# A change to a kernel

A Trainium2 kernel in Tile. Each change is traced through the code before it is run; then its result is given, and at the end why.

## The inputs

From the reference program:

~~~python
D_MODEL = 1024
BATCH = 1
SEQ = 512
DEPTH = 2
A_HEADS = 8
A_HEAD_DIM = 64
A_WIDTH = A_HEADS * A_HEAD_DIM
A_DECAY_LORA = 64
A_ICLR_LORA = 64
A_GATE_LORA = 128
A_PROJ = 3 * A_WIDTH + A_DECAY_LORA + A_ICLR_LORA + A_GATE_LORA
A_GN_EPS = 64e-5
B_HEADS = 4
B_QK_DIM = 128
B_V_DIM = 256
B_QK_WIDTH = B_HEADS * B_QK_DIM
B_V_WIDTH = B_HEADS * B_V_DIM
B_CHUNK = 128
B_ROPE_BASE = 10000.0
B_GN_EPS = 1e-5
C_WIDTH = 512
C_GROUP = 16
C_GROUPS = C_WIDTH // C_GROUP
C_STATE = 64
C_DT_MIN = 1e-3
C_DT_MAX = 1e-1
PROJ_TOTAL = A_PROJ + 2 * B_QK_WIDTH + 2 * B_V_WIDTH + C_WIDTH + 3 * D_MODEL
PROJ_SPLITS = (A_PROJ,
               A_PROJ + B_QK_WIDTH,
               A_PROJ + 2 * B_QK_WIDTH,
               A_PROJ + 2 * B_QK_WIDTH + B_V_WIDTH,
               A_PROJ + 2 * B_QK_WIDTH + 2 * B_V_WIDTH,
               A_PROJ + 2 * B_QK_WIDTH + 2 * B_V_WIDTH + C_WIDTH)
BRANCH_ROWS = A_WIDTH + B_V_WIDTH + C_WIDTH
D_FF = 4 * D_MODEL
LN_EPS = 1e-5
~~~

The reference program's inputs, by name, type and shape:

~~~text
x: float32 [1, 512, 1024]
w_in: float32 [2, 1024, 8448]
b_gate: float32 [2, 3072]
a_shift: float32 [2, 1792]
a_w0: float32 [2, 512]
a_w2: float32 [2, 64, 512]
a_a0: float32 [2, 512]
a_a2: float32 [2, 64, 512]
a_g2: float32 [2, 128, 512]
a_kk: float32 [2, 8, 64]
a_ka: float32 [2, 8, 64]
a_rk: float32 [2, 8, 64]
a_lnx_g: float32 [2, 8, 64]
a_lnx_b: float32 [2, 8, 64]
c_lam_re: float32 [2, 32, 64]
c_lam_im: float32 [2, 32, 64]
c_log_dt: float32 [2, 32]
c_b_re: float32 [2, 32, 64, 16]
c_b_im: float32 [2, 32, 64, 16]
c_c_re: float32 [2, 32, 16, 64]
c_c_im: float32 [2, 32, 16, 64]
c_d: float32 [2, 32, 16]
c_w_glu: float32 [2, 512, 512]
c_b_glu: float32 [2, 512]
w_branch: float32 [2, 2048, 1024]
w_out: float32 [2, 1024, 1024]
ln1_g: float32 [2, 1024]
ln1_b: float32 [2, 1024]
w_ff1: float32 [2, 1024, 4096]
w_ff2: float32 [2, 4096, 1024]
ln2_g: float32 [2, 1024]
ln2_b: float32 [2, 1024]
~~~

## The kernel

This version passes the check below. Parts that the changes do not touch are left out, as marked.

~~~python
import math
from contextlib import ExitStack, contextmanager
import numpy as np
import concourse.bacc as bacc
import concourse.bass as bass
import concourse.tile as tile
from concourse import mybir
from concourse.bass_utils import run_bass_kernel_spmd
F32 = mybir.dt.float32
F32R = mybir.dt.float32r
AF = mybir.ActivationFunctionType
ALU = mybir.AluOpType
# ... lines 13 to 18 left out
T = 512
# ... lines 20 to 65 left out
class Hybrid:
    def __init__(self, ctx, tc, a, dbg=None):
        self.tc, self.nc, self.a = tc, tc.nc, a
        self.dbg = dbg or {}
        E = ctx.enter_context
        pool = lambda name, **k: E(tc.tile_pool(name=name, bufs=1, **k))
# ... lines 72 to 76 left out
        self.ps = pool("psum", space=PSUM)
        nc = self.nc
        self.K = self.cp.tile([128, K_TL0], F32, name="kconst")
        nc.sync.dma_start(out=self.K, in_=a["kconst"][:, 0:K_TL0])
        self.ident = self.K[:, K_ID:K_ID + 128]
        self.bias = self.cp.tile([128, 4], F32, name="biases")
        for i, v in enumerate((LN_EPS, 64e-5, math.pi / 2, 0.0)):
            nc.gpsimd.memset(self.bias[:, i:i + 1], v)
        self.xscr = self.dram.tile([T, D], F32, name="xscr")
        self.n = self.nb = 0
        self.queued = {}
    def nm(self, s):
        self.n += 1
        return f"{s}_{self.n}"
    def tap(self, name, ap):
# ... lines 92 to 100 stand in the diff
        return self.sp.tile(shape, dt, tag=tag, bufs=bufs, name=self.nm(tag))
    def wblk(self, src, a_, b_, extra=None):
        nc = self.nc
        with self.ahead(-2000000):
            raw = self.wp.tile([128, a_, b_], F32, tag="raw", bufs=3, name=self.nm("raw"))
            nc.sync.dma_start(out=raw, in_=src)
            pool = extra or self.wp
            wh = pool.tile([128, a_, b_], F32R, tag="wh", bufs=2 if extra else 3, name=self.nm("wh"))
            nc.scalar.copy(out=wh, in_=raw)
            wl = pool.tile([128, a_, b_], F32R, tag="wl", bufs=2 if extra else 3, name=self.nm("wl"))
            nc.vector.tensor_tensor(wl, raw, wh.bitcast(F32), op=SUB)
        return wh, wl
    @contextmanager
    def ahead(self, base):
        tc = self.tc
        keep, tc.cur_priority = tc.cur_priority, base + self.queued.get(base, 0)
        yield
        self.queued[base] = tc.cur_priority - base
        tc.cur_priority = keep
# ... lines 120 to 124 left out
    def split(self, hi, lo, src, scale=None):
        nc = self.nc
        if scale is None:
            nc.scalar.copy(out=hi, in_=src)
# ... lines 129 to 132 left out
    def proj(self, c0, n, consume):
        w = self.a["w_in"][self.l].rearrange("(k p) c -> p k c", p=128)
        for i in range(n):
            wh, wl = self.wblk(w[:, :, c0 + 128 * i:c0 + 128 * (i + 1)], 8, 128)
            ps = self.gps()
            for k in range(8):
                self.mm3(ps, wh[:, k, :], wl[:, k, :], self.xh[:, k, :], self.xl[:, k, :], k == 0, k == 7)
            with self.ahead(-1000000):
# ... lines 141 to 144 left out
    def put_xT(self, t, x):
        nc = self.nc
        for g in range(2):
            ps = self.mps().rearrange("p (k c) -> p k c", k=4)
# ... lines 149 to 172 left out
    def reduce_angle(self, pool, th, shape, tag):
        V = self.nc.vector
        n = pool.tile(shape, F32, name=self.nm(tag + "n"), tag=tag + "n")
        V.tensor_scalar(n, th, 1.0 / TWO_PI, MAGIC, op0=MUL, op1=ADD)
        V.tensor_scalar(n, n, MAGIC, None, op0=SUB)
        for c in (6.28125, 0.0019350051879882812, TWO_PI - 6.28125 - 0.0019350051879882812):
            V.scalar_tensor_tensor(th, n, -c, th, op0=MUL, op1=ADD)
    def exp(self, pool, out, x, shape, tag):
        V = self.nc.vector
        n = pool.tile(shape, F32, name=self.nm(tag + "n"), tag=tag + "n")
        r = pool.tile(shape, F32, name=self.nm(tag + "r"), tag=tag + "r")
        e = pool.tile(shape, mybir.dt.int32, name=self.nm(tag + "e"), tag=tag + "e")
        V.tensor_scalar(r, x, -87.0, 88.0, op0=ALU.max, op1=ALU.min)
        V.tensor_scalar(n, r, 1.0 / math.log(2.0), MAGIC, op0=MUL, op1=ADD)
        V.tensor_scalar(n, n, MAGIC, None, op0=SUB)
# ... lines 188 to 194 left out
        V.scalar_tensor_tensor(out, n, 1.0, e.bitcast(F32), op0=ADD, op1=MUL)
# ... lines 196 to 201 left out
    def s5_setup(self, pool, keep):
        nc, par = self.nc, self.par
        V = nc.vector
        self.cw = keep.tile([128, 1024], F32, tag="cw", name=self.nm("cw"))
# ... lines 206 to 208 left out
        k = lambda tag, dt=F32: keep.tile([128, 16], dt, tag="s1" + tag, name=self.nm("s1" + tag))
# ... lines 210 to 219 left out
        V.scalar_tensor_tensor(fl, fh.bitcast(F32), 6.28125, th, op0=MUL, op1=SUB)
# ... lines 221 to 223 left out
    def s5_weights(self, pool):
# ... lines 225 to 230 left out
        V = nc.vector
        self.exp(pool, dt, ldt, [128, 256], "s2")
        V.tensor_tensor(mag, lr, dt, op=MUL)
        self.exp(pool, mag, mag, [128, 256], "s2")
        V.tensor_tensor(th, li, dt, op=MUL)
# ... lines 236 to 239 left out
        V.tensor_tensor(c, c, mag, op=MUL)
        V.tensor_scalar(c, c, 1.0, None, op0=SUB)
        V.tensor_tensor(s, s, mag, op=MUL)
        V.tensor_tensor(den, lr, lr, op=MUL)
        V.tensor_tensor(dt, li, li, op=MUL)
        V.tensor_tensor(den, den, dt, op=ADD)
        V.reciprocal(den, den)
        V.tensor_tensor(fre, c, lr, op=MUL)
        V.tensor_tensor(dt, s, li, op=MUL)
        V.tensor_tensor(fre, fre, dt, op=ADD)
        V.tensor_tensor(fre, fre, den, op=MUL)
        V.tensor_tensor(fim, s, lr, op=MUL)
        V.tensor_tensor(dt, c, li, op=MUL)
        V.tensor_tensor(fim, fim, dt, op=SUB)
        V.tensor_tensor(fim, fim, den, op=MUL)
# ... lines 255 to 257 left out
        for part in range(2):
            for m in range(4):
# ... lines 260 to 264 left out
                o2 = t2[:, 128 * m:128 * (m + 1)].rearrange("p (g s) -> p g s", g=2)
                V.tensor_tensor(o1, bre if part == 0 else bim, fr, op=MUL)
                V.tensor_tensor(o2, bim if part == 0 else bre, fi, op=MUL)
# ... lines 268 to 274 left out
    def s5_u(self, pool):
# ... lines 276 to 278 left out
        def consume(i, ps):
            u = pool.tile([128, T], F32, tag="u", bufs=4, name=self.nm("u"))
            nc.scalar.copy(out=u, in_=ps)
            uh = pool.tile([128, T], F32R, tag="uh", bufs=1, name=self.nm("uh"))
            ul = pool.tile([128, T], F32R, tag="ul", bufs=1, name=self.nm("ul"))
            nc.scalar.copy(out=uh, in_=u)
# ... lines 285 to 291 left out
    def s5_main(self, pool):
        nc, par = self.nc, self.par
        V, G = nc.vector, nc.gpsimd
        iota = self.K[:, K_IOTA:K_IOTA + T]
        page = lambda tag, bufs=1, dt=F32: pool.tile([128, T], dt, tag=tag, bufs=bufs, name=self.nm(tag))
        self.yg = [None] * 4
        for m in range(4):
            ws = pool.tile([128, 2, 4, 128], F32R, tag="cws", bufs=2, name=self.nm("cws"))
            us = pool.tile([128, 4, T], F32R, tag="cus", bufs=2, name=self.nm("cus"))
            for st in range(4):
                r = slice(32 * st, 32 * st + 32)
                nc.gpsimd.dma_start(out=us[r], in_=self.ust[m, st // 2].rearrange("(j r) t -> r j t", r=32))
# ... lines 304 to 310 stand in the diff
                q, a_ = page("cq", 2), page("ca", 2)
                V.tensor_scalar(q, iota, sc(self.s5f), MAGIC, op0=MUL, op1=ADD)
                V.tensor_scalar(a_, iota, sc(self.s5fh), None, op0=MUL)
                V.scalar_tensor_tensor(q, q, MAGIC, a_, op0=SUB, op1=SUB)
                V.scalar_tensor_tensor(q, iota, sc(self.s5nfl), q, op0=MUL, op1=ADD)
                V.tensor_scalar(q, q, 0.4999999, -0.4999999, op0=ALU.min, op1=ALU.max)
                s, c = a_, page("cc", 2)
                self.sincos(s, c, q, sign=-1.0)
                bre, bim = self.mps(), self.mps()
                for part, b in ((0, bre), (1, bim)):
                    nc.tensor.matmul(b, lhsT=ws[:, part, j, :], rhs=us[:, j, :], start=True, stop=True)
                t1, t2, t3, t4 = page("c1", 2), page("c2", 2), page("c3", 2), page("c4", 2)
# ... lines 323 to 328 left out
                zr, zi = page("czr"), page("czi")
# ... lines 330 to 332 left out
                xr, xi, t5, t6 = page("c1", 2), page("c3", 2), page("c2", 2), page("c4", 2)
# ... lines 334 to 339 left out
                for part, x_, first in ((0, xr, True), (512, xi, False)):
                    nc.tensor.matmul(yps[32 * j:32 * j + 32, :], lhsT=self.cw[:, part + 32 * pr:part + 32 * pr + 32],
                                     rhs=x_, start=first, stop=not first, tile_position=(0, 32 * j))
            y, g1, g2 = self.u[m], page("cg1"), page("cg2")
            V.tensor_tensor(y, y, yps, op=ADD)
# ... lines 345 to 352 left out
        yh = pool.tile([128, 4, T], F32R, tag="cus", bufs=2, name=self.nm("cyh"))
        yl = pool.tile([128, 4, T], F32R, tag="cus", bufs=2, name=self.nm("cyl"))
        yh, yl = ([t[:, m, :] for m in range(4)] for t in (yh, yl))
        for m in range(4):
            self.split(yh[m], yl[m], self.yg[m])
        w = self.a["c_w_glu"][self.l].rearrange("(k p) c -> p k c", p=128)
        self.ycs = self.dram.tile([4, 128, T], F32, name=self.nm("ycs"))
        for m in range(4):
# ... lines 361 to 365 left out
                ps = self.mps()
                for k in range(4):
                    self.mm3(ps, wh[:, k, :], wl[:, k, :], yh[k], yl[k], k == 0, k == 3)
                g1 = page("cg1")
# ... lines 370 to 377 left out
    def interleave(*parts):
        parts = list(parts)
        while parts:
            for g in list(parts):
                if next(g, 0) == 0:
                    parts.remove(g)
    def a_proj(self, pool):
        nc, par = self.nc, self.par
# ... lines 386 to 389 left out
        def consume(i, ps):
            t = pool.tile([128, T], F32, tag="az%d" % max(0, i - 11), bufs=1, name=self.nm("az"))
# ... lines 392 to 403 left out
                self.zg = t
        self.proj(0, 14, consume)
    def a_setup(self, pool):
        nc, par = self.nc, self.par
        self.w2a2 = pool.tile([128, T], F32, tag="w2a2", name=self.nm("w2a2"))
        nc.sync.dma_start(out=self.w2a2[0:64], in_=self.a["a_w2"][self.l])
        nc.sync.dma_start(out=self.w2a2[64:128], in_=self.a["a_a2"][self.l])
        self.g2 = pool.tile([128, T], F32, tag="g2", name=self.nm("g2"))
        nc.sync.dma_start(out=self.g2, in_=self.a["a_g2"][self.l])
        self.hw0 = self.small([128, 8], "hw0", 1)
        nc.scalar.mul(out=self.hw0, in_=par[:, P_W0:P_W0 + 8], mul=0.5)
# ... lines 415 to 428 stand in the diff
        I64 = self.K[:, K_I64:K_I64 + 64]
        r, k, v = page("ar"), page("ak"), page("av")
        for i, t in enumerate((r, k, v)):
            nc.sync.dma_start(out=t, in_=self.zs[4 * i + p])
        RAV = page("RAV", 1, (128, 8, 192))
        BK = page("BK", 1, (128, 8, 128))
        A_ = (slice(64, 128), slice(128, 192))
        Vc = (slice(128, 192), slice(64, 128))
        Bc = (slice(0, 64), slice(64, 128))
        Kc = (slice(64, 128), slice(0, 64))
        for h in range(2):
            nc.sync.dma_start(out=RAV[H[h], :, Vc[h]], in_=c64(self.zs[8 + p][H[h], :]))
        ld, cs, a, Pi = page("ald"), page("acs"), page("aa"), page("aPi")
        ps = self.mps()
        PE.matmul(ps, lhsT=self.w2a2[0:64, 128 * p:128 * p + 128], rhs=self.zwa[0:64, :], start=True, stop=True)
        S.activation(ld, ps, AF.Tanh, scale=0.5, bias=self.hw0[:, p:p + 1])
        V.tensor_scalar(ld, ld, -0.5 * EH, -0.5 * EH, op0=MUL, op1=ADD)
        ps = self.mps()
        PE.matmul(ps, lhsT=self.w2a2[64:128, 128 * p:128 * p + 128], rhs=self.zwa[64:128, :], start=True, stop=True)
        S.activation(a, ps, AF.Tanh, scale=0.5, bias=self.hw0[:, 4 + p:5 + p])
        V.tensor_scalar(a, a, 0.5, 0.5, op0=MUL, op1=ADD)
        V.tensor_tensor_scan(cs, self.K[:, K_RST:K_RST + T], ld, 0.0, op0=MUL, op1=ADD)
        V.tensor_tensor(ld, cs, ld, op=SUB)
        S.activation(ld, ld, AF.Exp)
        S.activation(Pi, cs, AF.Exp, scale=-1.0)
        P_ = cs
        S.activation(P_, cs, AF.Exp)
# ... lines 456 to 458 left out
        kk, m = page("asq"), page("ao")
        S.activation(kk, k, AF.Square, scale=col(P_KK))
        ps = self.mps()
        PE.matmul(ps, lhsT=self.K[:, K_BO:K_BO + 128], rhs=kk, start=True, stop=True)
        V.tensor_scalar(kk, ps, 1e-24, None, op0=ALU.max)
        S.activation(kk, kk, AF.Sqrt)
        V.reciprocal(kk, kk)
        V.scalar_tensor_tensor(kk, k, col(P_KK), kk, op0=MUL, op1=MUL)
        V.tensor_scalar(m, a, col(P_KA), self.oka[:, p:p + 1], op0=MUL, op1=ADD)
        V.tensor_tensor(k, k, m, op=MUL)
        V.tensor_tensor(a, kk, a, op=MUL)
        V.scalar_tensor_tensor(m, r, col(P_RK), k, op0=MUL, op1=MUL)
        ps = self.mps()
        PE.matmul(ps, lhsT=self.K[:, K_BO:K_BO + 128], rhs=m, start=True, stop=True)
        V.tensor_tensor(v, ps, v, op=MUL)
# ... lines 474 to 476 left out
        RT = kept("RT", (128, 8, 64))
        S.copy(out=RT, in_=RAV[:, :, 0:64])
        for h in range(2):
            V.scalar_tensor_tensor(RAV[H[h], :, A_[h]], c64(kk)[H[h]], -1.0, c64(ld)[H[h]], op0=MUL, op1=MUL)
            V.tensor_tensor(BK[H[h], :, Bc[h]], c64(a)[H[h]], c64(Pi)[H[h]], op=MUL)
            V.tensor_tensor(BK[H[h], :, Kc[h]], c64(k)[H[h]], c64(Pi)[H[h]], op=MUL)
        yield
        AB = kept("AB", (128, 2, 8, 128))
        AA = page("AA", 1, (128, 2, 8, 64))
        for h in range(2):
            for g in range(2):
                ps = self.mps().rearrange("p (c n) -> p c n", c=4)
                for i in range(4):
                    c = 4 * g + i
                    rhs = RAV[H[h], c, :].rearrange("p (s i) -> p s i", i=64)
                    rhs = rhs[:, 0:2, :] if h == 0 else rhs[:, 0:3:2, :]
                    PE.matmul(ps[:, i, :].rearrange("p (s i) -> p s i", i=64), lhsT=BK[H[h], c, :], rhs=rhs,
                              start=True, stop=True)
                for o, dst in ((0, AB[:, h, 4 * g:4 * g + 4, 0:64]), (64, AA[:, h, 4 * g:4 * g + 4, :])):
                    V.tensor_tensor(dst, ps[:, :, o:o + 64],
                                    self.K[:, K_MA + o:K_MA + o + 64].unsqueeze(1).to_broadcast([128, 4, 64]), op=MUL)
        for h in range(2):
            ps = self.mps().rearrange("p (c n) -> p c n", c=8)
            for c in range(8):
                PE.transpose(ps[:, c, :], BK[H[h], c, :], I64[H[h], :])
            S.copy(out=AB[:, h, :, 64:128], in_=ps)
        yield
        nsc = self.dram.tile([16, 64, 64], F32, name=self.nm("nsc"))
        for h in range(2):
            nc.sync.dma_start(out=nsc[8 * h:8 * h + 8].rearrange("c j i -> j c i"), in_=AA[H[h], h])
# ... lines 507 to 525 stand in the diff
        G = nc.gpsimd
        page = lambda tag, bufs=1, shape=(128, T): pool.tile(list(shape), F32, tag=tag, bufs=bufs, name=self.nm(tag))
        nsc = self.ah[p]["nsc"]
        tsc = self.dram.tile([16, 2, 32, 32], F32, name=self.nm("tsc"))
        NL = page("NL", 1, (128, 32, 32))
        TL = page("TL", 1, (128, 8, 32))
        tmp = page("TLt", 1, (128, 8, 32))
        for b in range(2):
            for q in range(4):
                nc.sync.dma_start(out=NL[32 * q + 16 * b:32 * q + 16 * b + 16],
                                  in_=nsc[:, 32 * b:32 * b + 32, 32 * b:32 * b + 32])
        nc.sync.dma_start(out=TL, in_=self.a["kconst"][:, K_TL0:K_TL0 + 256].rearrange("p (c r) -> p c r", r=32))
        for s in range(31):
            n = 31 - s
            G.tensor_tensor(tmp[:, :, 0:n], NL[:, s:s + 1, s + 1:32].to_broadcast([128, 8, n]),
                              TL[:, :, s:s + 1].to_broadcast([128, 8, n]), op=MUL)
            G.tensor_tensor(TL[:, :, s + 1:32], TL[:, :, s + 1:32], tmp[:, :, 0:n], op=ADD)
        for b in range(2):
            for q in range(4):
# ... lines 545 to 551 stand in the diff
        col = lambda b: par[:, b + p:b + p + 1]
        H = (slice(0, 64), slice(64, 128))
        I64 = self.K[:, K_I64:K_I64 + 64]
        tsc, AJ, AB, AVX, RT, vb, pc = (self.ah[p][n] for n in ("tsc", "AJ", "AB", "AVX", "RT", "vb", "pc"))
        v = page("avb")
        nc.sync.dma_start(out=v, in_=vb)
        Pt = page("Pt", 1, (128, 8, 64))
        T1 = Y = page("T1", 1, (128, 8, 32))
        for h in range(2):
            V.memset(Pt[64 * h + 32:64 * h + 64, :, 0:32], 0.0)
            for b in range(2):
                nc.sync.dma_start(out=Pt[64 * h + 32 * b:64 * h + 32 * b + 32, :, 32 * b:32 * b + 32],
# ... lines 564 to 570 stand in the diff
                PE.matmul(ps[b1, c, :], lhsT=AJ[b0, c, :], rhs=T1[b0, c, :], start=True, stop=True,
                          tile_position=(64 * h, 64 * h + 32))
# ... lines 573 to 579 stand in the diff
                PE.matmul(ps[b0, c, :], lhsT=Y[b1, c, :], rhs=Pt[b1, c, 32:64], start=True, stop=True,
                          tile_position=(64 * h + 32, 64 * h))
        for h in range(2):
            b0 = slice(64 * h, 64 * h + 32)
# ... lines 584 to 603 stand in the diff
                              start=True, stop=True)
# ... lines 605 to 624 stand in the diff
                    V.tensor_scalar(nst[H[h], h], ps[H[h], 0:64], pc[H[h], c:c + 1], None, op0=MUL)
                st = nst
# ... lines 627 to 633 stand in the diff
        V.tensor_tensor(oc, po, mean.unsqueeze(2).to_broadcast([128, 8, 64]), op=SUB)
        S.activation(o2, oc, AF.Square)
        V.tensor_reduce(out=rstd, in_=o2, op=ADD, axis=AX.X)
# ... lines 637 to 655 stand in the diff
        cos, sin = self.K[:, K_COS:K_COS + T], self.K[:, K_SIN:K_SIN + T]
        qk = []
        def rope(i, ps):
            o = pool.tile([128, T], F32, tag="bq", bufs=3, name=self.nm("bq"))
            sw = pool.tile([128, T], F32, tag="bsw", bufs=1, name=self.nm("bsw"))
            V.tensor_tensor(o, ps, cos, op=MUL)
            V.tensor_tensor(sw[64:128], ps[0:64], sin[0:64], op=MUL)
            V.tensor_tensor(sw[0:64], ps[64:128], sin[64:128], op=MUL)
            V.tensor_tensor(o, o, sw, op=ADD)
            qk.append(o)
        self.proj(C_Q + 128 * h, 1, rope)
        self.proj(C_K + 128 * h, 1, rope)
        q, k = qk
        v = pool.tile([128, 4, 256], F32, tag="bv", bufs=1, name=self.nm("bv"))
        ws = [self.wblk(w[:, 4 * i:4 * i + 4, C_V + 256 * h:C_V + 256 * h + 256], 4, 256) for i in range(2)]
        for t in range(4):
            ps = self.gps()[:, 0:256]
            for kk in range(8):
                wh, wl = ws[kk // 4]
                s = slice(128 * t, 128 * t + 128)
                xh, xl = self.xh[:, kk, s], self.xl[:, kk, s]
                self.mm3(ps, xh, xl, wh[:, kk % 4, :], wl[:, kk % 4, :], kk == 0, kk == 7)
            S.copy(out=v[:, t, :], in_=ps)
# ... lines 679 to 685 stand in the diff
            V.scalar_tensor_tensor(t[:, 0:128], ps[:, 0:128], kd, self.K[:, K_MB:K_MB + 128], op0=MUL, op1=MUL)
            if jc < 3:
                S.activation(t[:, 128:n], ps[:, 128:n], AF.Copy, scale=kd)
            sT.append(t)
        on = pool.tile([128, 4, 256], F32, tag="bon", bufs=1, name=self.nm("bon"))
# ... lines 691 to 697 stand in the diff
                ic = 2 * half + i
                for jc in range(ic + 1):
                    o = 128 * (ic - jc)
                    PE.matmul(po[:, i, :], lhsT=sT[jc][:, o:o + 128], rhs=v[:, jc, :], start=jc == 0, stop=jc == ic)
                V.bn_stats(st[:, i, :], po[:, i, :])
                V.bn_aggr(mv[:, i, :], st[:, i, :])
            hs = slice(2 * half, 2 * half + 2)
            rs, nb = self.small([128, 2], "brs"), self.small([128, 2], "bnb")
            V.tensor_tensor(rs, mv[:, :, 1], g2[:, hs], op=MUL)
            S.activation(rs, rs, AF.Sqrt, bias=self.bias[:, 0:1])
            V.reciprocal(rs, rs)
            V.tensor_tensor(rs, rs, g1[:, hs], op=MUL)
            V.scalar_tensor_tensor(nb, mv[:, :, 0], -1.0, rs, op0=MUL, op1=MUL)
            for i in range(2):
# ... lines 712 to 724 stand in the diff
            nc.sync.dma_start(out=self.ybs[2 * h + i], in_=g)
            self.tap("yb%d" % (2 * h + i), g)
    def gates(self, pool):
        nc = self.nc
        hb = self.small([128, 24], "hbg", 1)
        nc.scalar.mul(out=hb, in_=self.par[:, P_BGATE:P_BGATE + 24], mul=0.5)
        self.gs = self.dram.tile([24, 128, T], F32, name=self.nm("gs"))
        def consume(i, ps):
            th = pool.tile([128, T], F32, tag="bg", bufs=3, name=self.nm("gth"))
# ... lines 734 to 740 stand in the diff
        wb = self.a["w_branch"][self.l]
        acc = [page("mg", 8) for _ in range(8)]
        order = ((2, 1536, 4, self.ycs), (1, 512, 8, self.ybs), (0, 0, 4, self.yas))
        for n, (br, row, nk, ysrc) in enumerate(order):
            yh, yl = [], []
# ... lines 746 to 753 stand in the diff
            blk = {}
            for i in range(8):
                th = page("gth", 3)
                nc.sync.dma_start(out=th, in_=self.gs[8 * br + i])
                f = i * 128 // bc
                if f not in blk:
                    blk[f] = self.wblk(w[:, :, bc * f:bc * (f + 1)], nk, bc)
                wh, wl = blk[f]
                s = slice(i * 128 % bc, i * 128 % bc + 128)
                ps = self.gps()
                for k in range(nk):
                    self.mm3(ps, wh[:, k, s], wl[:, k, s], yh[k], yl[k], k == 0, k == nk - 1)
                if n == 0:
                    V.scalar_tensor_tensor(acc[i], th, 1.0, ps, op0=ADD, op1=MUL)
                else:
# ... lines 769 to 781 stand in the diff
        for n in range(2):
            ws = []
            for i in range(4):
                self.nb += 1
                ws.append(self.wblk(w[:, 2 * i:2 * i + 2, 512 * n:512 * n + 512], 2, 512, extra if self.nb % 5 > 2 else None))
            for t in range(4):
                ps = self.gps()
                s = slice(128 * t, 128 * t + 128)
                for k in range(8):
                    wh, wl = ws[k // 2]
                    self.mm3(ps, xh[k][:, s], xl[k][:, s], wh[:, k % 2, :], wl[:, k % 2, :], k == 0, k == 7)
                sink(n, t, ps)
    def layer(self, l):
        tc, nc, a = self.tc, self.nc, self.a
        V, S = nc.vector, nc.scalar
        self.l = l
        src = a["x"] if l == 0 else self.xscr
        if l == 0:
            with tc.tile_pool(name="xin", bufs=1) as xin:
                self.new_xT()
                for t in range(4):
                    x = xin.tile([128, D], F32, tag="xin", bufs=4, name=self.nm("xin"))
                    nc.sync.dma_start(out=x, in_=src[128 * t:128 * t + 128])
                    self.put_xT(t, x)
        self.par = self.xp.tile([128, P_CRE], F32, tag="par", name=self.nm("par"))
        nc.sync.dma_start(out=self.par, in_=a["pack"][l, :, 0:P_CRE])
        self.ybs = self.dram.tile([8, 128, T], F32, name=self.nm("ybs"))
# ... lines 809 to 816 stand in the diff
                        with P("cset", "left") as cs:
                            self.s5_weights(cs)
# ... lines 819 to 833 stand in the diff
                        self.a_inv(ak, 1)
                        self.interleave(post(0), prep(2))
# ... lines 836 to 850 stand in the diff
                        nc.sync.dma_start(out=xr[t], in_=src[128 * t:128 * t + 128])
                    y = [row("yb") for _ in range(4)]
                    def sink(n, t, ps):
                        s = slice(512 * n, 512 * n + 512)
                        V.scalar_tensor_tensor(y[t][:, s], xr[t][:, s], ALPHA, ps, op0=MUL, op1=ADD)
                    self.token_major(a["w_out"][l].rearrange("(k p) c -> p k c", p=128), mh, ml, sink, w2p)
            self.new_xT()
            x1 = []
            for t in range(4):
                x1.append(row("xr"))
                self.layer_norm(y[t], x1[t], G1, B1)
                self.put_xT(t, x1[t])
                self.tap("x1_%d" % t, x1[t])
            G2, B2 = self.ln_gb(post, a["ln2_g"], a["ln2_b"])
# ... lines 865 to 867 left out
            with P("ff", "right") as fp:
                for c in range(4):
                    hh, hl = [], []
                    for i in range(8):
                        o = 1024 * c + 128 * i
                        wh, wl = self.wblk(w1[:, :, o:o + 128], 8, 128)
                        ps = self.gps()
                        for k in range(8):
                            self.mm3(ps, wh[:, k, :], wl[:, k, :], self.xh[:, k, :], self.xl[:, k, :], k == 0, k == 7)
                        r = fp.tile([128, T], F32, tag="fr", bufs=2, name=self.nm("fr"))
                        S.activation(r, ps, AF.Relu)
                        hh.append(fp.tile([128, T], F32R, tag="hh", bufs=16, name=self.nm("hh")))
                        hl.append(fp.tile([128, T], F32R, tag="hl", bufs=16, name=self.nm("hl")))
# ... lines 881 to 900 left out
def build(tc, a, dbg=None, layers=L):
    with ExitStack() as ctx:
# ... lines 903 to 905 left out
def layout(i):
    f = {k: np.ascontiguousarray(v) for k, v in i.items()}
    tiles = lambda v: v.reshape(L, -1, 128).transpose(0, 2, 1)
    pair = lambda v: v.reshape(L, 16, 128).transpose(0, 2, 1)
    pack = np.zeros((L, 128, NPAR), np.float32)
    for at, n in ((P_MU, "a_shift"), (P_W0, "a_w0"), (P_A0, "a_a0"), (P_KK, "a_kk"), (P_KA, "a_ka"), (P_RK, "a_rk"),
                  (P_LG, "a_lnx_g"), (P_LB, "a_lnx_b"), (P_CD, "c_d"), (P_BGLU, "c_b_glu"), (P_BGATE, "b_gate")):
        v = tiles(f[n].reshape(L, -1))
        pack[:, :, at:at + v.shape[2]] = v
# ... lines 915 to 917 left out
    for at, n in ((P_CRE, "c_c_re"), (P_CIM, "c_c_im")):
# ... lines 919 to 924 left out
    for at, v in ((Q_LR, f["c_lam_re"]), (Q_LI, f["c_lam_im"]),
                  (Q_LDT, np.broadcast_to(f["c_log_dt"][:, :, None], (L, 32, 64)))):
        v = np.broadcast_to(v.reshape(L, 4, 8, 1, 64), (L, 4, 8, 16, 64)).transpose(0, 2, 3, 1, 4)
        cp[:, :, at:at + 256] = v.reshape(L, 128, 256)
    for at, n in ((Q_BRE, "c_b_re"), (Q_BIM, "c_b_im")):
# ... lines 930 to 939 left out
def kernel(**inputs):
    nc = bacc.Bacc("TRN2", target_bir_lowering=False, num_devices=1)
    arrays, aps = {}, {}
    for n, v in layout(inputs).items():
        arrays["in_" + n] = v
        aps[n] = nc.dram_tensor("in_" + n, v.shape, mybir.dt.from_np(v.dtype), kind="ExternalInput").ap()
# ... lines 946 to 950 left out
~~~

## The check

Each version is built for the chip and then run in the instruction-level simulator with its race detector on. The run must end, and the outputs must be finite and agree with the reference within bounds. A version can fail by a data race, a semaphore race, a deadlock, NaN or inf, wrong values, a read of memory that it has not written, or a refusal by the build. The simulator fills memory that was never written with NaN and refuses most reads of bytes that still belong to an earlier tile. Tile gives a tile its slot at its first write; tiles of one tag take their slots in the order in which the code first writes them, while other ready work may be reordered; a deadlock over slots is found when the kernel is built. The race detector takes semaphore waits and drains, with what follows from them, as order. Queue order serves between TensorE's matmuls and transposes, except in the row-tile case below; on another engine it does not order a compute instruction's write after an earlier compute instruction's read, whatever the distance. It also counts as data races, when nothing orders them, two engines on one PSUM bank and 32-partition quadrant, reads included; two matmuls from different row tiles of one tiling mode into one bank and quadrant; and two Pool instructions in which different Q7 cores both read or both write the same 16 partitions, the cores being counted from each operand's start partition. A wait on an engine's compute instruction covers its earlier compute instructions. Most reads of SBUF or PSUM bytes last written under another tensor's name are refused, padding included.

## Change 1, to the kernel above

~~~diff
--- before.py
+++ after.py
@@ -92,9 +92,9 @@
         if name in self.dbg:
             self.nc.sync.dma_start(out=self.dbg[name], in_=ap)
     def gps(self):
-        return self.ps.tile([128, 512], F32, tag="g", bufs=3, name=self.nm("g"))
+        return self.ps.tile([128, 512], F32, tag="g", bufs=2, name=self.nm("g"))
     def mps(self):
-        return self.ps.tile([128, 512], F32, tag="m", bufs=3, name=self.nm("m"))
+        return self.ps.tile([128, 512], F32, tag="m", bufs=4, name=self.nm("m"))
     def bps(self):
         return self.ps.tile([128, 512], F32, tag="b", bufs=2, name=self.nm("b"))
     def small(self, shape, tag, bufs=3, dt=F32):
@@ -304,7 +304,7 @@
                 for part in range(2):
                     nc.gpsimd.dma_start(out=ws[r, part], in_=self.wst[st % 2, part, :, 128 * m:128 * m + 128]
                                         .rearrange("(j r) s -> r j s", r=32))
-            yps = self.bps()
+            yps = self.mps()
             for j in range(4):
                 pr = 4 * m + j
                 sc = lambda t: t[:, pr:pr + 1]
@@ -415,14 +415,14 @@
         self.oka = self.small([128, 4], "oka", 1)
         nc.vector.tensor_scalar(self.oka, par[:, P_KA:P_KA + 4], -1.0, 1.0, op0=MUL, op1=ADD)
         self.yas = self.dram.tile([4, 128, T], F32, name=self.nm("yas"))
-        self.sbd = [pool.tile([128, 2, 64], F32, tag="sbd%d" % i, name=self.nm("sbd")) for i in range(2)]
+        self.sbd = [pool.tile([128, 2, 64], F32, tag="sbd%d" % i, name=self.nm("sbd")) for i in range(4)]
         for s in self.sbd:
             nc.gpsimd.memset(s, 0.0)
     def a_prep(self, pool, keep, p):
         nc, par = self.nc, self.par
         V, G, S, PE = nc.vector, nc.gpsimd, nc.scalar, nc.tensor
         page = lambda tag, bufs=1, shape=(128, T): pool.tile(list(shape), F32, tag=tag, bufs=bufs, name=self.nm(tag))
-        kept = lambda tag, shape: keep.tile(list(shape), F32, tag=tag, bufs=2, name=self.nm(tag))
+        kept = lambda tag, shape: keep.tile(list(shape), F32, tag=tag + str(p % 3), bufs=1, name=self.nm(tag))
         col = lambda b: par[:, b + p:b + p + 1]
         c64 = lambda t: t.rearrange("p (c i) -> p c i", i=64)
         H = (slice(0, 64), slice(64, 128))
@@ -507,19 +507,18 @@
         AJ = kept("AJ", (128, 8, 32))
         for h in range(2):
             S.copy(out=AJ[64 * h:64 * h + 32], in_=AA[64 * h:64 * h + 32, h, :, 32:64])
-        AVX = kept("AVX", (128, 2, 8, 128))
+        AVX = kept("AVX", (128, 3, 8, 64))
         for h in range(2):
             ps = self.mps().rearrange("p (c n) -> p c n", c=8)
             for c in range(8):
                 PE.transpose(ps[:, c, :], RAV[H[h], c, 64:192], I64[H[h], :])
-            S.copy(out=AVX[:, h, :, 0:64], in_=ps)
+            S.copy(out=AVX[:, h], in_=ps)
         ps = self.mps().rearrange("p (c n) -> p c n", c=8)
         for c in range(8):
             for h in range(2):
                 o = H[1 - h]
-                PE.matmul(ps[H[h], c, :], lhsT=AA[o, h, c, :], rhs=AVX[o, h, c, 0:64], start=True, stop=True)
-        for h in range(2):
-            S.copy(out=AVX[H[h], h, :, 64:128], in_=ps[H[h]])
+                PE.matmul(ps[H[h], c, :], lhsT=AA[o, h, c, :], rhs=AVX[o, h, c, :], start=True, stop=True)
+        S.copy(out=AVX[:, 2], in_=ps)
         self.ah[p] = dict(nsc=nsc, AJ=AJ, AB=AB, AVX=AVX, RT=RT, vb=vb, pc=pc)
     def a_inv(self, pool, p):
         nc = self.nc
@@ -545,7 +544,7 @@
                 nc.sync.dma_start(out=tsc[:, b, 8 * q:8 * q + 8, :],
                                   in_=TL[32 * q + 16 * b:32 * q + 16 * b + 16])
         self.ah[p]["tsc"] = tsc
-    def a_post(self, pool, p):
+    def a_post(self, pool, p, bank):
         nc, par = self.nc, self.par
         V, G, S, PE = nc.vector, nc.gpsimd, nc.scalar, nc.tensor
         page = lambda tag, bufs=1, shape=(128, T): pool.tile(list(shape), F32, tag=tag, bufs=bufs, name=self.nm(tag))
@@ -564,7 +563,7 @@
                                   in_=tsc[8 * h:8 * h + 8, b].rearrange("c j r -> j c r"))
         for h in range(2):
             V.transpose(T1[64 * h:64 * h + 32], Pt[64 * h:64 * h + 32, :, 0:32])
-        ps = self.bps().rearrange("p (c n) -> p c n", c=16)
+        ps = bank().rearrange("p (c n) -> p c n", c=16)
         for c in range(8):
             for h in range(2):
                 b0, b1 = slice(64 * h, 64 * h + 32), slice(64 * h + 32, 64 * h + 64)
@@ -573,7 +572,7 @@
         for h in range(2):
             b1 = slice(64 * h + 32, 64 * h + 64)
             V.tensor_copy(Y[b1], ps[b1, 0:8, :])
-        ps = self.bps().rearrange("p (c n) -> p c n", c=16)
+        ps = bank().rearrange("p (c n) -> p c n", c=16)
         for c in range(8):
             for h in range(2):
                 b0, b1 = slice(64 * h, 64 * h + 32), slice(64 * h + 32, 64 * h + 64)
@@ -584,20 +583,20 @@
             V.tensor_copy(Pt[b0, :, 32:64], ps[b0, 0:8, :])
         yield
         WM = page("WM", 1, (128, 8, 64))
-        GM = page("GM", 1, (128, 8, 128))
+        GM = page("GM", 2, (128, 8, 128))
         for g in range(2):
             cs4 = slice(4 * g, 4 * g + 4)
-            ps = self.bps().rearrange("p (c n) -> p c n", c=4)
+            ps = bank().rearrange("p (c n) -> p c n", c=4)
             for i in range(4):
                 for h in range(2):
-                    PE.matmul(ps[H[h], i, :], lhsT=Pt[H[h], 4 * g + i, :], rhs=AVX[H[h], h, 4 * g + i, :],
-                              start=True, stop=True)
+                    PE.matmul(ps[H[h], i, :].rearrange("p (s i) -> p s i", i=64), lhsT=Pt[H[h], 4 * g + i, :],
+                              rhs=AVX[H[h], h:3:2 - h, 4 * g + i, :], start=True, stop=True)
             S.copy(out=WM[:, cs4, :], in_=ps[:, :, 0:64])
             for h in range(2):
-                V.tensor_copy(AVX[H[h], h, cs4, 0:64], ps[H[h], :, 64:128])
+                V.tensor_copy(AVX[H[h], h, cs4, :], ps[H[h], :, 64:128])
         for g in range(2):
             cs4 = slice(4 * g, 4 * g + 4)
-            ps = self.bps().rearrange("p (c n) -> p c n", c=4)
+            ps = bank().rearrange("p (c n) -> p c n", c=4)
             for i in range(4):
                 for h in range(2):
                     PE.matmul(ps[H[h], i, :], lhsT=WM[H[h], 4 * g + i, :], rhs=AB[H[h], h, 4 * g + i, :],
@@ -605,20 +604,20 @@
             V.tensor_tensor(GM[:, cs4, 0:64], ps[:, :, 0:64], RT[:, cs4, :], op=ADD)
             V.tensor_tensor(GM[:, cs4, 64:128], ps[:, :, 64:128], I64.unsqueeze(1).to_broadcast([128, 4, 64]), op=ADD)
         yield
-        po = self.bps().rearrange("p (t h d) -> p t h d", t=4, h=2)
+        po = bank().rearrange("p (t h d) -> p t h d", t=4, h=2)
         st = None
         for c in range(8):
             rows = H[c % 2]
             for h in range(2):
-                PE.matmul(po[rows, c // 2, h, :], lhsT=AB[:, h, c, 0:64], rhs=AVX[:, h, c, 0:64], start=h == 0,
+                PE.matmul(po[rows, c // 2, h, :], lhsT=AB[:, h, c, 0:64], rhs=AVX[:, h, c, :], start=h == 0,
                           stop=c == 0 and h == 1)
             if c:
                 PE.matmul(po[rows, c // 2], lhsT=GM[:, c, 0:64], rhs=st, start=False, stop=True)
             if c < 7:
-                ps = self.bps()
-                nst = self.sbd[c % 2]
+                ps = bank()
+                nst = self.sbd[2 * (p % 2) + c % 2]
                 for h in range(2):
-                    PE.matmul(ps[H[h], 0:64], lhsT=AB[:, h, c, 64:128], rhs=AVX[:, h, c, 0:64], start=True, stop=c == 0)
+                    PE.matmul(ps[H[h], 0:64], lhsT=AB[:, h, c, 64:128], rhs=AVX[:, h, c, :], start=True, stop=c == 0)
                     if c:
                         PE.matmul(ps[H[h], 0:64], lhsT=GM[H[h], c, 64:128], rhs=st[H[h], h], start=False, stop=True)
                 for h in range(2):
@@ -627,7 +626,7 @@
                 if c % 3 == 2:
                     yield
         po = po.rearrange("p t h d -> p (t h) d")
-        oc, o2 = page("WM", 1, (128, 8, 64)), page("GM", 1, (128, 8, 64))
+        oc, o2 = AVX[:, 2], RT
         mean, rstd = self.small([128, 8], "agm"), self.small([128, 8], "agr")
         V.tensor_reduce(out=mean, in_=po, op=ADD, axis=AX.X)
         V.tensor_scalar(mean, mean, 1.0 / 64, None, op0=MUL)
@@ -637,19 +636,19 @@
         S.activation(rstd, rstd, AF.Sqrt, scale=1.0 / 64, bias=self.bias[:, 1:2])
         V.reciprocal(rstd, rstd)
         V.tensor_tensor(oc, oc, rstd.unsqueeze(2).to_broadcast([128, 8, 64]), op=MUL)
-        ps = self.bps()
+        ps = bank()
         of = oc.rearrange("p (t h) d -> p t (h d)", h=2)
         for t in range(4):
             PE.transpose(ps[:, 128 * t:128 * t + 128], of[:, t, :], self.ident)
-        y = page("GM", 1, (128, 8, 64)).rearrange("p c i -> p (c i)")
+        y = RT.rearrange("p c i -> p (c i)")
         S.activation(y, ps, AF.Identity, scale=col(P_LG), bias=col(P_LB))
         V.tensor_tensor(y, y, v, op=ADD)
-        ps = self.bps()
+        ps = bank()
         PE.matmul(ps, lhsT=self.g2[:, 128 * p:128 * p + 128], rhs=self.zg, start=True, stop=True)
         V.tensor_tensor(y, y, ps, op=MUL)
         nc.sync.dma_start(out=self.yas[p], in_=y)
         self.tap("ya%d" % p, y)
-    def b_head(self, pool, h):
+    def b_head(self, pool, gp, h):
         nc = self.nc
         V, G, S, PE = nc.vector, nc.gpsimd, nc.scalar, nc.tensor
         w = self.a["w_in"][self.l].rearrange("(k p) c -> p k c", p=128)
@@ -679,7 +678,7 @@
         sT = []
         for jc in range(4):
             n = T - 128 * jc
-            ps = self.gps()
+            ps = self.bps()
             PE.matmul(ps[:, 0:n], lhsT=k[:, 128 * jc:128 * jc + 128], rhs=q[:, 128 * jc:T], start=True, stop=True)
             t = pool.tile([128, n], F32, tag="bs%d" % jc, bufs=1, name=self.nm("bs"))
             kd = self.K[:, K_KD + 4 * h + jc:K_KD + 4 * h + jc + 1]
@@ -691,7 +690,7 @@
         g1 = self.K[:, K_G1 + 4 * h:K_G1 + 4 * h + 4]
         g2 = self.K[:, K_G2 + 4 * h:K_G2 + 4 * h + 4]
         for half in range(2):
-            po = self.gps().rearrange("p (i e) -> p i e", i=2)
+            po = self.bps().rearrange("p (i e) -> p i e", i=2)
             st = self.small([128, 2, 6], "bst")
             mv = self.small([128, 2, 2], "bmv")
             for i in range(2):
@@ -712,13 +711,13 @@
                 S.activation(on[:, 2 * half + i, :], po[:, i, :], AF.Identity, scale=rs[:, i:i + 1], bias=nb[:, i:i + 1])
         gs = []
         def gate(i, ps):
-            g = pool.tile([128, T], F32, tag="bg", bufs=3, name=self.nm("bg"))
+            g = gp.tile([128, T], F32, tag="bg", bufs=3, name=self.nm("bg"))
             S.activation(g, ps, AF.Tanh, scale=0.5)
             V.scalar_tensor_tensor(g, g, 1.0, ps, op0=ADD, op1=MUL)
             gs.append(g)
         self.proj(C_G + 256 * h, 2, gate)
         for i, g in enumerate(gs):
-            pt = self.gps()
+            pt = self.bps()
             for t in range(4):
                 PE.transpose(pt[:, 128 * t:128 * t + 128], on[:, t, 128 * i:128 * i + 128], self.ident)
             V.scalar_tensor_tensor(g, pt, 0.5, g, op0=MUL, op1=MUL)
@@ -734,7 +733,7 @@
             nc.scalar.activation(th, ps, AF.Tanh, scale=0.5, bias=hb[:, i:i + 1])
             nc.sync.dma_start(out=self.gs[i], in_=th)
         self.proj(C_GATE, 24, consume)
-    def branches(self, pool):
+    def branches(self, pool, more):
         nc, par = self.nc, self.par
         V, S = nc.vector, nc.scalar
         page = lambda tag, bufs=1, dt=F32: pool.tile([128, T], dt, tag=tag, bufs=bufs, name=self.nm(tag))
@@ -746,8 +745,9 @@
             for k in range(nk):
                 y = page("yf", 2)
                 nc.sync.dma_start(out=y, in_=ysrc[k])
-                yh.append(page("yh", 8, F32R))
-                yl.append(page("yl", 8, F32R))
+                where = more if k > 3 else pool
+                yh.append(where.tile([128, T], F32R, tag="yh", bufs=4, name=self.nm("yh")))
+                yl.append(where.tile([128, T], F32R, tag="yl", bufs=4, name=self.nm("yl")))
                 self.split(yh[k], yl[k], y)
             w = wb[row:row + 128 * nk].rearrange("(k p) c -> p k c", p=128)
             bc = 1024 // nk
@@ -769,13 +769,13 @@
                     V.scalar_tensor_tensor(th, th, 1.0, ps, op0=ADD, op1=MUL)
                     V.tensor_tensor(acc[i], acc[i], th, op=ADD)
         return acc
-    def merged(self, pool, acc):
-        page = lambda tag, bufs=1, dt=F32: pool.tile([128, T], dt, tag=tag, bufs=bufs, name=self.nm(tag))
+    def merged(self, pool, more, acc):
         mh, ml = [], []
         for i in range(8):
             self.tap("mg%d" % i, acc[i])
-            mh.append(page("yh", 8, F32R))
-            ml.append(page("yl", 8, F32R))
+            where = more if i > 3 else pool
+            mh.append(where.tile([128, T], F32R, tag="yh", bufs=4, name=self.nm("mh")))
+            ml.append(where.tile([128, T], F32R, tag="yl", bufs=4, name=self.nm("ml")))
             self.split(mh[i], ml[i], acc[i], 0.5)
         return mh, ml
     def token_major(self, w, xh, xl, sink, extra):
@@ -809,8 +809,8 @@
         P = lambda name, side: tc.tile_pool(name=name, bufs=1, side=side, reuse_waits="tile")
         with ExitStack() as left:
             with P("zpool", "right") as zp:
-                with P("bpool", "right") as bp:
-                    with P("cpool", "left") as cpl:
+                with P("gpool", "right") as gp:
+                    with P("bpool", "right") as bp, P("cpool", "left") as cpl:
                         self.s5_u(cpl)
                         self.a_setup(zp)
                         self.a_proj(zp)
@@ -819,15 +819,14 @@
                             self.s5_setup(cs, cpl)
                         with P("cmain", "left") as cm:
                             self.s5_main(cm)
-                    with self.ahead(500000):
-                        self.gates(bp)
                         for h in range(4):
-                            self.b_head(bp, h)
-                    akeep = ExitStack()
-                    ak = akeep.enter_context(P("akeep", "left"))
+                            self.b_head(bp, gp, h)
+                    akeep, akeep2 = ExitStack(), ExitStack()
+                    ak, ak2 = akeep.enter_context(P("akeep", "left")), akeep2.enter_context(P("akeep2", "left"))
                     self.ah = {}
                     with P("aprep", "left") as ap:
-                        prep, post = lambda p: self.a_prep(ap, ak, p), lambda p: self.a_post(ak, p)
+                        prep = lambda p: self.a_prep(ap, ak2 if p == 2 else ak, p)
+                        post = lambda p: self.a_post(ak, p, self.mps if p % 2 else self.bps)
                         self.interleave(prep(0))
                         self.a_inv(ak, 0)
                         self.interleave(prep(1))
@@ -836,15 +835,19 @@
                         self.a_inv(ak, 2)
                         self.interleave(post(1), prep(3))
                         self.a_inv(ak, 3)
-                with P("br", "right") as br:
-                    self.interleave(post(2))
-                    self.interleave(post(3))
-                    acc = self.branches(br)
+                    with self.ahead(500000):
+                        self.gates(gp)
+                with P("br", "right") as br, ExitStack() as right:
+                    self.interleave(post(2), post(3))
+                    akeep2.close()
+                    with P("br2", "right") as br2:
+                        acc = self.branches(br, br2)
+                    br3 = right.enter_context(P("br3", "right"))
                     akeep.close()
                     post, w2p = left.enter_context(P("post", "left")), left.enter_context(P("w2", "left"))
                     row = lambda tag: post.tile([128, D], F32, tag=tag, bufs=4, name=self.nm(tag))
                     G1, B1 = self.ln_gb(post, a["ln1_g"], a["ln1_b"])
-                    mh, ml = self.merged(br, acc)
+                    mh, ml = self.merged(br, br3, acc)
                     xr = []
                     for t in range(4):
                         xr.append(row("xr"))
~~~

### Trace

1. The hunks, in order.
 - `gps` goes from 3 to 2 banks and `mps` from 3 to 4.
 - `yps` moves from tag b to tag m.
 - `sbd` becomes four tiles.
 - `kept` uses tags suffixed with `p % 3`, bufs 1.
 - `AVX` becomes (128,3,8,64), with X in block 2.
 - `a_post` takes `bank`. `GM` gets 2 bufs, and the Pt matmul's rhs becomes `h:3:2 - h`.
 - The state tile becomes `sbd[2 * (p % 2) + c % 2]`.
 - `oc`, `o2` and `y` reuse `AVX[:, 2]` and `RT`.
 - `b_head` moves sT, po and pt to tag b, and `bg` to `gp`.
 - `branches` and `merged` split yh/yl over two pools.
 - `layer` reorders the pools, moves `b_head` and `gates`, and interleaves post(2) with post(3).

2. PSUM total: 2 + 4 + 2 = 8 banks of 2 KiB per partition. The Trainium skill's PSUM page gives 8, so it fits exactly.

3. Can `yps` on tag m starve `bre`/`bim`? First writes for m=0 run: bre0, bim0, yps, bre1, bim1, bre2, and so on. A strict rotation over 4 would put bim2 on the slot of yps and hang. The old `a_post` held `po` while seven `ps = self.bps()` passed through a tag of 2, which a rotation could not allow, so a free slot is taken. With yps held, three slots serve bre/bim pairs. Each pair is released by vector work that needs no later m tile. After j=3, `V.tensor_tensor(y, y, yps, op=ADD)` frees yps. No cycle.

4. Does `AVX` keep its meaning? For h=0, `RAV[..., 64:192]` is A then V, so the transpose puts A on rows 0–63. For h=1 it is V then A, so A lies on rows 64–127. Rows `H[h]` of block h therefore hold A, and the other half holds V. The AA matmul contracts rows `o` (V) and writes `ps[H[h], c]`. Both halves of all 8 c are written before `S.copy(out=AVX[:, 2], in_=ps)`, shape (128,8,64) on both sides. Every byte of X is written under the same name.

5. Slice of the Pt matmul: h=0 gives 0:3:2, blocks 0 and 2; h=1 gives 1:3:1, blocks 1 and 2. Both give [A, X] as [64,2,64]. The output view (s i) puts A·Pt in columns 0–63 and X·Pt in 64–127, as the following copies expect. Partition comes from dim 0 alone; later dims step inside the row, so the operand is legal by the Trainium skill's SBUF page. Output is 4×128 fp32 = one bank. The write-back to `AVX[H[h], h, cs4, :]` for g=0 touches c 0–3 while g=1 reads c 4–7. The later po matmuls read 128 rows: U on one half, V on the other, as before.

6. Are `AVX[:, 2]` and `RT` dead when reused? X is last read in the Pt matmuls of g=1; po and ps take only blocks h = 0, 1. `RT` is last read in `V.tensor_tensor(GM[:, cs4, 0:64], ps[:, :, 0:64], RT[:, cs4, :], op=ADD)`. `oc` depends on finished `po`. `o2` in RT is squared, then reduced into rstd before `y` overwrites RT; Tile tracks that WAR. `AVX[:, 2]` is contiguous 512 elements, so `of[:, t, :]` is 128 wide. The values are preserved.

7. `sbd`: posts 0 and 2 use tiles 0 and 1; posts 1 and 3 use 2 and 3. All four are memset, and only diagonal blocks are written later, so the full read `rhs=st` finds zeros off the diagonal. Two interleaved posts share none.

8. Kept slots: p=0 → RT0 in ak, p=1 → RT1 in ak, p=2 → RT2 in ak2, p=3 → RT0 in ak again. prep(3) waits for post(0), which is traced earlier. This matters because post(1) and prep(3) both draw on tag m, whose first writes keep code order: post(1) may wait for a prep(3) write. Does prep(3) wait for post(1) in turn? Its RT0, AB0, AJ0 and AVX0 come from post(0), and its aprep pages from prep(2). `po` of post(1) holds one m slot, leaving three. The definition of `pc` is left out, so its tag cannot be checked. On the printed lines no cycle closes.

9. post(2) with post(3): trace order is stage 1 of 2, stage 1 of 3, stage 2 of 2. `Pt`, `T1`, `WM` and `avb` have one slot. Does Pt3, traced before the last reader of Pt2, block that reader? Pt3's first write only waits for a release; post(2) leads on every shared tag and uses bank b while post(3) uses m, so post(2) needs nothing of post(3). `avb` of post(3) waits for the end of post(2), and only post(3)'s tail needs it. GM has two slots. The small tags have 3. Delay, not deadlock.

10. `b_head` on tag b: sT tiles are freed by their copies, po is freed by the activations, and pt by the vector op; at most one live at a time is needed, with two slots. These precede post(0)'s use of b. `gps` with 2 slots serves only projections, v, branches and token_major, each consumed at once.

11. `gates(gp)` follows the A preparation at priority 500000. Tag `bg` order is heads, then gates; three slots, with two held per head. Branch 2 loads `self.gs`, written under that DRAM tile. `br` may reuse gp's bytes but waits for those tiles, and gates need nothing of br.

12. Pool nesting. Right: zp, gp, bp; bp closes after cpool, gp after gates, then br, br2 closed, br3. Left: ak, ak2, aprep; aprep closes, then ak2, then ak. Each close is the top of its side. `right` closes br3 before br, after token_major has read mh/ml.

13. yh/yl: br holds k 0–3, br2 holds 4–7; four slots each. Branch 1 waits for branch 2's matmuls on the first four, which do not need branch 1. merged repeats this with br3.

14. Space. A phase: three kept sets of 2+8+1+6 = 17 KiB replace two of 19 (+13), GM +4, sbd +1, while bp without bg (21 KiB) is gone: net less. Branch phase: ak stays 34+15 = 49 KiB as before, and br plus br2 equals the old br. Growth elsewhere includes 1 KiB of sbd; a total cannot be formed.

15. Forecast: every examined suspicion closed. The riskiest new access is the interleaved post(2)/post(3) with one-slot tags and separate banks, closed by post(2) leading on each shared tag and by `self.mps if p % 2 else self.bps`. Residual doubt: the unseen `pc` tag and the small growth. A pass is expected.

Verdict before the run: it passes the check (chance of passing: 82 in 100).

### Result

The version passed the check.

## Why change 1 passed

A near version deadlocked:

~~~text
DeadlockException: Deadlock detected!
Tile par_1655_9225 (needed by I-9226, InstDMACopy from kernel.py::807) is waiting for a slot of tag 'par' of pool 'xT' (bufs=1); all of that tag's slots are held by par_15_150.
Tile avb_988_5418 (needed by I-5419, InstDMACopy from kernel.py::557) is waiting for a slot of tag 'avb' of pool 'akeep' (bufs=1); all of that tag's slots are held by avb_983_5368.
Tile b_1014_5633 (needed by I-5634, InstMatmult from kernel.py::621) is waiting for a slot of tag 'b' of pool 'psum' (bufs=2); all of that tag's slots are held by b_1005_5564, b_1013_5623.
[cut]
~~~

From that version to this one (the hunks that bear on the fault; 19 others are left out):

~~~diff
--- before.py
+++ after.py
@@ -416,5 +416,5 @@
         nc.vector.tensor_scalar(self.oka, par[:, P_KA:P_KA + 4], -1.0, 1.0, op0=MUL, op1=ADD)
         self.yas = self.dram.tile([4, 128, T], F32, name=self.nm("yas"))
-        self.sbd = [pool.tile([128, 2, 64], F32, tag="sbd%d" % i, name=self.nm("sbd")) for i in range(2)]
+        self.sbd = [pool.tile([128, 2, 64], F32, tag="sbd%d" % i, name=self.nm("sbd")) for i in range(4)]
         for s in self.sbd:
             nc.gpsimd.memset(s, 0.0)
@@ -585,5 +584,5 @@
         yield
         WM = page("WM", 1, (128, 8, 64))
-        GM = page("GM", 1, (128, 8, 128))
+        GM = page("GM", 2, (128, 8, 128))
         for g in range(2):
             cs4 = slice(4 * g, 4 * g + 4)
@@ -617,7 +616,7 @@
             if c < 7:
                 ps = bank()
-                nst = self.sbd[c % 2]
+                nst = self.sbd[2 * (p % 2) + c % 2]
                 for h in range(2):
-                    PE.matmul(ps[H[h], 0:64], lhsT=AB[:, h, c, 64:128], rhs=AVX[:, h, c, 0:64], start=True, stop=c == 0)
+                    PE.matmul(ps[H[h], 0:64], lhsT=AB[:, h, c, 64:128], rhs=AVX[:, h, c, :], start=True, stop=c == 0)
                     if c:
                         PE.matmul(ps[H[h], 0:64], lhsT=GM[H[h], c, 64:128], rhs=st[H[h], h], start=False, stop=True)
~~~

The riskiest place is `self.interleave(post(2), post(3))`. The loop yields at `if c % 3 == 2`, so post(3)'s c = 0 to 2 are traced before post(2)'s c = 3. `nst = self.sbd[2 * (p % 2) + c % 2]` keeps the two states apart, and `page("GM", 2, (128, 8, 128))` gives each post its own GM slot.

The near version had `nst = self.sbd[c % 2]` and a single GM slot. Post(2)'s c = 3 state matmul reads `sbd[0]`, which post(3)'s c = 2 rewrites. That rewrite needs GM of post(3), whose only slot stays with post(2) until its c = 7 matmul into `po`. The cycle closes there.

The message fits by count of names: b_1005 is post(2)'s `po`, 1006 to 1008 its c = 0 to 2, 1009 to 1012 post(3)'s m tiles, b_1013 c = 3 and b_1014 c = 4. So b_1013 is never emptied. The avb and par waits are likely consequences. The rule, a tag's slot passes on only at release while conflicting tracked accesses keep traced order, comes from the code and the message. Which of the two lines alone suffices: not run.

On a chip. No chip run of this version is shown, and a pass in the simulator leaves that open.

The trace in hindsight. The forecast was right. Steps 7 ("Two interleaved posts share none") and 9 ("GM has two slots") decided it.

Step 10 is false: `gps` "serves only projections, v, branches and token_major"; the feed-forward loop in `layer` also calls `self.gps()`.

Step 14 is false: "ak stays 34+15 = 49 KiB"; `a_inv` also puts NL, TL and TLt in ak, 4 + 1 + 1 KiB, so 55 on the printed lines, before and after.

Step 15 credits `self.mps if p % 2 else self.bps`, but the near version also gave posts 2 and 3 separate tags and still hung.

Step 8 rested on the left-out `pc`; step 14 formed no total. The pass settles both doubts for the build.

To carry over. When two generators that yield inside a loop are newly interleaved, check every carried buffer and every one-slot tag they share: a state tile that the second rewrites while it waits for a slot the first holds closes a cycle if the first must still read that tile after the rewrite and before it frees the slot.
